# A change to a kernel

A Trainium2 kernel in Tile. Each change is traced through the code before it is run; then its result is given, and at the end why.

## The inputs

From the reference program:

~~~python
D_MODEL = 1024
BATCH = 1
SEQ = 1024
DEPTH = 1
N_MEM = 256
EPS = 1e-6
NEG_INF = -1e30
D_FF = 2816
N_HEADS_A = 8
D_QK = 64
D_V = 64
Q_LORA = 256
KV_LORA = 256
N_IDX = 4
D_IDX = 64
TOPK_MAX = 256
Q_BLOCK = 128
CONV_CH = 512
CONV_WIDTH = 31
N_HEADS_M = 4
D_HEAD_M = 128
N_BRANCH = 3
SPLITS = (Q_LORA, KV_LORA, D_IDX, N_IDX, 2 * CONV_CH, N_HEADS_M * D_HEAD_M, N_BRANCH * D_MODEL)
D_IN = sum(SPLITS)
kernel_name = "hybrid_dsa_conformer_memory_block"
_drawn_inputs = setup_inputs
def setup_inputs(seed: int = 0) -> dict:
    key = jax.random.key(seed)
    ks = iter(jax.random.split(key, 40))
    def dense(shape, fan_in):
        return jax.random.normal(next(ks), (DEPTH,) + shape, jnp.float32) * (fan_in ** -0.5)
    def gain(n):
        return 1.0 + 0.02 * jax.random.normal(next(ks), (DEPTH, n), jnp.float32)
    def bias(n):
        return 0.02 * jax.random.normal(next(ks), (DEPTH, n), jnp.float32)
    x = jax.random.normal(next(ks), (BATCH, SEQ, D_MODEL), jnp.float32)
    mem = jax.random.normal(next(ks), (BATCH, N_MEM, D_MODEL), jnp.float32)
    return {
        "x": x, "mem": mem,
        "ffn1_pre_g": gain(D_MODEL), "ffn1_post_g": gain(D_MODEL),
        "ffn1_w_gu": dense((D_MODEL, 2 * D_FF), D_MODEL), "ffn1_w_down": dense((D_FF, D_MODEL), D_FF),
        "mix_pre_g": gain(D_MODEL), "mix_post_g": gain(D_MODEL),
        "w_in": dense((D_MODEL, D_IN), D_MODEL),
        "q_norm_g": gain(Q_LORA), "kv_norm_g": gain(KV_LORA),
        "w_uq": dense((Q_LORA, N_HEADS_A * D_QK), Q_LORA),
        "w_uk": dense((KV_LORA, N_HEADS_A, D_QK), KV_LORA),
        "w_uv": dense((KV_LORA, N_HEADS_A, D_V), KV_LORA),
        "w_idx_q": dense((Q_LORA, N_IDX * D_IDX), Q_LORA),
        "idx_ln_g": gain(D_IDX), "idx_ln_b": bias(D_IDX),
        "w_dsa_o": dense((N_HEADS_A * D_V, D_MODEL), N_HEADS_A * D_V),
        "w_dw": dense((CONV_WIDTH, CONV_CH), CONV_WIDTH), "b_dw": bias(CONV_CH),
        "conv_ln_g": gain(CONV_CH), "conv_ln_b": bias(CONV_CH),
        "w_conv_out": dense((CONV_CH, D_MODEL), CONV_CH),
        "mem_norm_g": gain(D_MODEL),
        "w_mem_kv": dense((D_MODEL, 2 * N_HEADS_M * D_HEAD_M), D_MODEL),
        "w_mem_o": dense((N_HEADS_M * D_HEAD_M, D_MODEL), N_HEADS_M * D_HEAD_M),
        "w_out": dense((D_MODEL, D_MODEL), D_MODEL),
        "ffn2_pre_g": gain(D_MODEL), "ffn2_post_g": gain(D_MODEL),
        "ffn2_w_gu": dense((D_MODEL, 2 * D_FF), D_MODEL), "ffn2_w_down": dense((D_FF, D_MODEL), D_FF),
    }
def setup_inputs(seed=0):
    import zlib
    import numpy as np
    out = dict(_drawn_inputs(seed))
    spreads = {}
    factors = {'ffn1_pre_g': 2.982,
     'ffn1_post_g': 4.151,
     'mix_post_g': 11.235,
     'q_norm_g': 4.911,
     'kv_norm_g': 8.0,
     'idx_ln_g': 5.5,
     'idx_ln_b': 5.389,
     'conv_ln_g': 29.592,
     'conv_ln_b': 34.56,
     'mem_norm_g': 8.0,
     'ffn2_pre_g': 23.153,
     'ffn2_post_g': 33.824,
     'b_dw': 5.812}
    for name, (base, spread) in spreads.items():
        noise = np.random.default_rng([zlib.crc32(name.encode()), seed]).standard_normal(out[name].shape)
        drawn = base * np.exp(spread * noise) if base else spread * noise
        out[name] = __import__('jax').numpy.asarray(drawn.astype(out[name].dtype))
    for name, factor in factors.items():
        out[name] = (out[name] * factor).astype(out[name].dtype)
    return out
~~~

## The kernel

This version passes the check below.

~~~python
from collections import deque
from contextlib import ExitStack
import concourse.bass as bass
import concourse.tile as tile
from concourse import mybir
from concourse.masks import make_identity
F32 = mybir.dt.float32
F32R = mybir.dt.float32r
BF16 = mybir.dt.bfloat16
I32 = mybir.dt.int32
AF = mybir.ActivationFunctionType
OP = mybir.AluOpType
AX = mybir.AxisListType
PSUM = bass.MemoryType.PSUM
P = 128
T = 1024
D = 1024
NT = T // P
KT = D // P
FF = 2816
NF = FF // P
NMEM = 256
EPS = 1e-6
NEG = -1e30
TOPK = 256
SLOTS = 50
C_U, C_QM, C_G = 580, 1604, 2116
H_A, DH = 8, 64
TAPS = 31
FIRST = TOPK // P
FILL_E = 0.7
FILL_M = 1.7
FILL_A = (0.7, 0.7)
LATE = 3
AHEAD = 3
ON_ACT = (1, 2, 3, 5)
SEL = list(range(FIRST, NT))
class Kern:
    def __init__(self, ctx, tc, A, out):
        self.tc, self.nc, self.A, self.out = tc, tc.nc, A, out
        nc = self.nc
        self.const = ctx.enter_context(tc.tile_pool(name="const", bufs=1))
        self.small = ctx.enter_context(tc.tile_pool(name="small", bufs=4))
        self.R = ctx.enter_context(tc.tile_pool(name="blocks", bufs=1))
        ps = ctx.enter_context(tc.tile_pool(name="psum", bufs=1, space=PSUM))
        self.free_slots, self.owner, self.rings = deque(range(SLOTS)), {}, {}
        self.pt = ps.tile([P, 8, 512], F32, name="banks")
        self.ident = self.const.tile([P, P], F32, name="ident")
        make_identity(nc, self.ident)
        self.S = {}
        dram = lambda name, shape, dt=F32: tc.dram_tile(shape, dt, name=name)
        self.x1 = dram("x1_spill", [T, D])
        self.x2 = dram("x2_spill", [T, D])
        self.sig = dram("gate_spill", [3, KT, P, T])
        self.qk = dram("qk_spill", [8, 2, P, T])
        self.vs = dram("v_spill", [NT, P, 1024])
        self.qm = dram("qm_spill", [4, P, T])
        self.mkv = dram("mkv_spill", [2, P, T])
        self.br = dram("branch_spill", [4, 2, P, T])
    def blk(self, name, shape, dt=F32):
        i = self.free_slots.popleft()
        t = self.R.tile(list(shape), dt, name=name, tag=f"s{i}")
        self.owner[id(t)] = (i, t)
        return t
    def free(self, *tiles, first=False):
        for t in tiles:
            if isinstance(t, (list, tuple)):
                self.free(*t, first=first)
            elif t is not None:
                (self.free_slots.appendleft if first else self.free_slots.append)(self.owner.pop(id(t))[0])
    def ring(self, **kw):
        for name, k in kw.items():
            self.rings[name] = deque(self.free_slots.popleft() for _ in range(k))
    def drop(self, *names, first=False):
        for n in names:
            (self.free_slots.extendleft if first else self.free_slots.extend)(self.rings.pop(n))
    def rt(self, ring, name, shape, dt=F32):
        q = self.rings[ring]
        i = q.popleft()
        q.append(i)
        return self.R.tile(list(shape), dt, name=name, tag=f"s{i}")
    def sm(self, name, n, dt=F32, bufs=4):
        return self.small.tile([P, n], dt, name=name, tag=name, bufs=bufs)
    def junk(self, shape, e="a"):
        n = shape[-1] if len(shape) == 2 else shape[1] * shape[2]
        j = self.small.tile([P, 1024], BF16, name="junk" + e, tag="junk" + e, bufs=1)[:, :n]
        return j if len(shape) == 2 else j.rearrange("p (a b) -> p a b", a=shape[1])
    def banks(self, **kw):
        self.bk = {n: deque(v) for n, v in kw.items()}
    def bank(self, group):
        q = self.bk[group]
        i = q.popleft()
        q.append(i)
        return self.pt[:, i] if isinstance(i, int) else self.pt[:, i[0]:i[0] + len(i)]
    def split(self, hi, lo, raw):
        self.nc.scalar.activation(hi, raw, AF.Copy)
        self.nc.vector.tensor_sub(lo, raw, hi.bitcast(F32))
    def weight(self, name, src, shape, ring="w", raw="wr"):
        raw = self.rt(raw, name + "r", shape)
        self.nc.sync.dma_start(raw, src)
        if ring:
            hi, lo = self.rt(ring, name + "h", shape, F32R), self.rt(ring, name + "l", shape, F32R)
        else:
            hi, lo = self.blk(name + "h", shape, F32R), self.blk(name + "l", shape, F32R)
        self.split(hi, lo, raw)
        return hi, lo
    def mm3(self, out, a, b, start, stop):
        mm = self.nc.tensor.matmul
        self.first = mm(out, a[0], b[0], start=start, stop=False)
        mm(out, a[0], b[1], start=False, stop=False)
        return mm(out, a[1], b[0], start=False, stop=stop)
    def bcast(self, name, *vecs):
        t = self.blk(name, [P, 1024])
        o = 0
        for v in vecs:
            n = v.shape[0]
            self.nc.sync.dma_start(t[:, o:o + n], v[None, :].to_broadcast([P, n]))
            o += n
        return t
    def rstd(self, ss, n, name):
        nc = self.nc
        w = ss.shape[1]
        v = self.sm(name + "v", w)
        nc.vector.tensor_scalar(v, ss, 1.0 / n, EPS, op0=OP.mult, op1=OP.add)
        nc.scalar.activation(v, v, AF.Sqrt)
        r = self.sm(name + "i", w)
        nc.vector.reciprocal(r, v)
        return r
    def rms(self, x, n, name="rn"):
        ss = self.sm(name + "s", 1)
        self.nc.scalar.activation(self.junk(x.shape), x, AF.Square, accum_out=ss)
        return self.rstd(ss, n, name)
    def norm_T(self, *a):
        self.run(self.norm_then_T(*a))
    def norm_then_T(self, x, g, xh, xl, col, kk, tp_group):
        nc = self.nc
        r = self.rms(x, D)
        xn = self.rt("xt", "xn", [P, D])
        nc.vector.scalar_tensor_tensor(xn, x, r, g, op0=OP.mult, op1=OP.mult)
        self.filled = None
        yield
        for k in range(0, KT, 4):
            tp = self.bank(tp_group).rearrange("p (a b) -> p a b", a=4)
            for q in range(4):
                tr = nc.tensor.transpose(tp[:, q], xn[:, (k + q) * P:(k + q + 1) * P], self.ident)
                if k == q == 0:
                    self.behind(tr, self.filled)
            for q in range(0, 4, kk):
                b = (k + q) // kk
                self.split(xh[b][:, :, col:col + P], xl[b][:, :, col:col + P], tp[:, q:q + kk])
    def new_x(self):
        return [[self.blk("xh", [P, 2, 512], F32R) for _ in range(4)],
                [self.blk("xl", [P, 2, 512], F32R) for _ in range(4)]]
    def xs(self, X, c, k, lo=0, n=512):
        return tuple(X[c][s][k // 2][:, k % 2, lo:lo + n] for s in range(2))
    def post(self, t, y, gpost, c, resid, dest):
        nc = self.nc
        xo = self.rt("xt", "xres", [P, D])
        nc.sync.dma_start(xo, resid[t * P:(t + 1) * P])
        r = self.rms(y, D)
        t1 = y if len(y.shape) == 2 else self.rt("xt", "t1", [P, D])
        t1v = t1 if len(y.shape) == 2 else t1.rearrange("p (a b) -> p a b", a=2)
        gv = gpost if len(y.shape) == 2 else gpost.rearrange("p (a b) -> p a b", a=2)
        nc.vector.scalar_tensor_tensor(t1v, y, r, gv, op0=OP.mult, op1=OP.mult)
        nc.vector.scalar_tensor_tensor(xo, t1, c, xo, op0=OP.mult, op1=OP.add)
        nc.sync.dma_start(dest[t * P:(t + 1) * P], xo)
        return xo
    def ffn(self, X, w_gu, w_dn, done, xt):
        nc = self.nc
        self.banks(two=[(0, 1), (2, 3)], one=[4, 5, 6, 7])
        self.ring(h=4, sg=2)
        y = [self.blk("y", [P, D]) for _ in range(NT)]
        late = []
        def down(t, parts, j):
            s = slice((t % 4) * P, (t % 4 + 1) * P)
            for c in range(2):
                cs = slice(c * 512, c * 512 + 512)
                py = self.bank("one")
                for z, (hT, wd) in enumerate(parts):
                    h = hT[t // 4]
                    self.mm3(py, (h[:, 0, s], h[:, 1, s]), (wd[0][:, cs], wd[1][:, cs]), z == 0, z == len(parts) - 1)
                if j == 0:
                    nc.vector.tensor_copy(y[t][:, cs], py)
                else:
                    nc.vector.tensor_add(y[t][:, cs], py, y[t][:, cs])
        for j in range(NF):
            if j == NF - LATE:
                self.drop("h")
            w = [self.weight("w", w_gu[:, o + j * P:o + (j + 1) * P].rearrange("(k p) f -> p k f", p=P), [P, KT, P])
                 for o in (0, FF)]
            hT = []
            for c in range(2):
                pg = self.bank("two")
                for g in range(2):
                    for k in range(KT):
                        self.mm3(pg[:, g], (w[g][0][:, k], w[g][1][:, k]), self.xs(X, c, k), k == 0, k == KT - 1)
                sg = self.rt("sg", "sg", [P, 2, 512])
                nc.scalar.activation(sg[:, 0], pg[:, 0], AF.Silu)
                nc.vector.tensor_mul(sg[:, 1], pg[:, 1], sg[:, 0])
                h = self.rt("h", "h", [P, 2, 512], F32R) if j < NF - LATE else self.blk("h", [P, 2, 512], F32R)
                self.split(h[:, 0], h[:, 1], sg[:, 1])
                hT.append(h)
            wd = self.weight("wd", w_dn[j * P:(j + 1) * P], [P, D], "w" if j < NF - LATE else None)
            if j < NF - LATE:
                for t in range(NT):
                    down(t, [(hT, wd)], j)
            else:
                late.append((hT, wd))
        self.free(X, first=True)
        self.drop("sg", "w")
        self.ring(xt=xt)
        for t in range(NT):
            down(t, late, j)
            if t % 4 == 3:
                self.free([p[0][t // 4] for p in late])
            done(t, y[t])
        self.free([p[1] for p in late])
    def lat_in(self, X, t, W, per, n):
        pc = self.bank("pc")
        c, s = t // 4, (t % 4) * P
        for k in range(KT):
            w, q = W[k // per], k % per
            self.mm3(pc[:, :n], self.xs(X, c, k, s, P), (w[0][:, q], w[1][:, q]), k == 0, k == KT - 1)
        return pc
    def lat_out(self, n, t, tp):
        c, s = t // 4, (t % 4) * P
        if t % 4 == 0:
            self.S.setdefault(n, []).append((self.blk(n + "h", [P, 2, 512], F32R), self.blk(n + "l", [P, 2, 512], F32R)))
        hi, lo = self.S[n][c]
        tv = tp[:, :256].rearrange("p (a b) -> p a b", a=2)
        self.split(hi[:, :, s:s + P], lo[:, :, s:s + P], tv)
    def latents(self, X):
        nc, A, S = self.nc, self.A, self.S
        W = A["w_in"]
        w0 = [self.weight("w", W[k * P:(k + 4) * P, 0:256].rearrange("(k p) f -> p k f", p=P), [P, 4, 256], None, "wr2") for k in (0, 4)]
        gl = self.bcast("glat", A["q_norm_g"], A["kv_norm_g"])
        ln = self.const.tile([P, 2], F32, name="idxln")
        for s in range(2):
            nc.sync.dma_start(ln[s * 64:(s + 1) * 64, 0:1], A["idx_ln_g"][:, None])
            nc.sync.dma_start(ln[s * 64:(s + 1) * 64, 1:2], A["idx_ln_b"][:, None])
        S["widx"] = self.const.tile([P, NT, 4], F32, name="widx")
        self.ring(cn=2)
        for t in range(NT):
            pc = self.lat_in(X, t, w0, 4, 256)
            r = self.rms(pc[:, :256], 256, "lq")
            cn = self.rt("cn", "cn", [P, 512])
            nc.vector.scalar_tensor_tensor(cn[:, :256], pc[:, :256], r, gl[:, :256], op0=OP.mult, op1=OP.mult)
            tp = self.bank("tpc")
            for q in range(2):
                nc.tensor.transpose(tp[:, q * P:(q + 1) * P], cn[:, q * P:(q + 1) * P], self.ident)
            self.lat_out("cq", t, tp)
            yield 2.8
        self.free(w0)
        w1 = [self.weight("w", W[k * P:(k + n) * P, 256:580].rearrange("(k p) f -> p k f", p=P), [P, n, 324], None, "wr2")
              for k, n in ((0, 3), (3, 3), (6, 2))]
        S["ki"] = (self.blk("kih", [P, T], F32R), self.blk("kil", [P, T], F32R))
        for t in range(NT):
            pc = self.lat_in(X, t, w1, 3, 324)
            ki = pc[:, 256:320]
            st = self.sm("lst", 3)
            nc.scalar.activation(self.junk((P, 256)), pc[:, :256], AF.Square, accum_out=st[:, 0:1])
            nc.vector.tensor_scalar(self.junk((P, 64), "v"), ki, 1.0, None, op0=OP.mult, op1=OP.add, accum_out=st[:, 2:3])
            mu = self.sm("lmu", 2)
            nc.vector.tensor_scalar_mul(mu[:, 0:1], st[:, 2:3], -1.0 / 64)
            nc.vector.tensor_scalar_mul(mu[:, 1:2], st[:, 2:3], -2.0 / 64)
            nc.scalar.activation(self.junk((P, 64)), ki, AF.Square, bias=mu[:, 1:2], scale=2.0, accum_out=st[:, 1:2])
            r = self.rstd(st[:, 0:2], 256, "lat")
            cn = self.rt("cn", "cn", [P, 512])
            nc.vector.scalar_tensor_tensor(cn[:, :256], pc[:, :256], r[:, 0:1], gl[:, 256:512], op0=OP.mult, op1=OP.mult)
            for d in range(2):
                nc.vector.tensor_scalar(cn[:, 256 + 64 * d:320 + 64 * d], ki, mu[:, 0:1], r[:, 1:2], op0=OP.add, op1=OP.mult)
            nc.vector.tensor_scalar_mul(S["widx"][:, t], pc[:, 320:324], 1.0 / 16)
            tp = self.bank("tpc")
            for q in range(3):
                nc.tensor.transpose(tp[:, q * P:(q + 1) * P], cn[:, q * P:(q + 1) * P], self.ident)
            self.lat_out("ckv", t, tp)
            ts = slice(t * P, (t + 1) * P)
            kn = cn[:, 384:512]
            nc.vector.tensor_scalar(kn, tp[:, 256:384], ln[:, 0:1], ln[:, 1:2], op0=OP.mult, op1=OP.add)
            self.split(S["ki"][0][:, ts], S["ki"][1][:, ts], kn)
            yield 3.7
        self.free(w1, gl)
        self.drop("cn")
    def proj64(self, w, m, C, c, group):
        pq = self.bank(group)
        for k in range(2):
            self.mm3(pq, (w[0][:, k, m * P:(m + 1) * P], w[1][:, k, m * P:(m + 1) * P]),
                     (C[c][0][:, k], C[c][1][:, k]), k == 0, k == 1)
        return pq
    def index_q(self):
        nc, A, S = self.nc, self.A, self.S
        w = self.weight("wiq", A["w_idx_q"].rearrange("(k p) f -> p k f", p=P), [P, 2, 256], None, "wr2")
        qi = S["qi"] = [self.blk("qi", [P, T], F32R) for _ in range(4)]
        for c in range(2):
            for m in range(2):
                pq = self.proj64(w, m, S["cq"], c, "one")
                cs = slice(c * 512, c * 512 + 512)
                for e in range(2):
                    a, b = (slice(0, 64), slice(64, P)) if e == 0 else (slice(64, P), slice(0, 64))
                    q = qi[2 * m + e]
                    nc.scalar.activation(q[a, cs], pq[a], AF.Copy)
                    nc.vector.tensor_sub(q[b, cs], pq[a], q[a, cs].bitcast(F32))
        self.free(w)
    def scores(self):
        nc, S = self.nc, self.S
        qi = S["qi"]
        self.ring(rl=2)
        sc = S["sc"] = []
        for i in SEL:
            n = (i + 1) * P
            ng = 1 if n <= 512 else 2
            s = self.blk("sc", [P, n])
            for h in range(4):
                pl = self.bank("two")[:, :ng, :n // ng]
                for a in range(ng):
                    for z in range(2):
                        nc.tensor.matmul(pl[:, a], qi[h][:, i * P:(i + 1) * P],
                                         S["ki"][z][:, a * (n // ng):(a + 1) * (n // ng)], start=z == 0, stop=z == 1)
                rl = self.rt("rl", "rl", [P, n])
                nc.scalar.activation(rl.rearrange("p (a b) -> p a b", a=ng), pl, AF.Relu)
                wh = S["widx"][:, i, h:h + 1]
                if h == 0:
                    nc.vector.tensor_scalar_mul(s, rl, wh)
                else:
                    nc.vector.scalar_tensor_tensor(s, rl, wh, s, op0=OP.mult, op1=OP.add)
            self.causal(s[:, i * P:])
            sc.append(s)
            yield 2.6
        self.drop("rl")
        self.free(qi, S["ki"])
    def causal(self, d):
        self.nc.gpsimd.affine_select(out=d, in_=d, compare_op=OP.is_ge, fill=NEG, base=0, pattern=[[-1, P]], channel_multiplier=1)
    def topk(self):
        nc, S = self.nc, self.S
        V = nc.vector
        sc = S["sc"]
        ns = [(i + 1) * P for i in SEL]
        m = len(SEL)
        on_act = set(ON_ACT)
        cst = lambda name, dt=F32, w=m: self.const.tile([P, w], dt, name="tk_" + name)
        order = [q for q in range(m) if q not in on_act] + sorted(on_act)
        nv = m - len(on_act)
        col = {q: z for z, q in enumerate(order)}
        ka, kb, nn = cst("ka"), cst("kb"), cst("nn")
        for q, n in enumerate(ns):
            z = col[q]
            V.memset(ka[:, z:z + 1], float(n - TOPK + 1))
            V.memset(kb[:, z:z + 1], float(2 * TOPK - 1 - n))
            V.memset(nn[:, z:z + 1], float(n))
        cnt, kth, goal, sg, ge, gi = cst("cnt"), cst("kth"), cst("goal"), cst("sg"), cst("ge"), cst("gi", I32)
        thr, cand, neg, zero = cst("thr"), cst("cand"), cst("neg"), cst("zero")
        def count(q, thr_ap, op):
            V.tensor_scalar(self.junk((P, ns[q]), "v"), sc[q], thr_ap, None, op0=op, op1=OP.add, accum_out=cnt[:, col[q]:col[q] + 1])
        def signs(q, bias, scale):
            z = col[q]
            nc.scalar.activation(self.junk((P, ns[q])), sc[q], AF.Sign, bias=bias[:, z:z + 1], scale=scale, accum_out=cnt[:, z:z + 1])
        V.memset(zero, 0.0)
        for q in range(m):
            signs(q, zero, 1.0)
        V.tensor_add(cnt, cnt, nn)
        V.tensor_scalar(ge, cnt, 2.0 * TOPK, None, op0=OP.is_ge)
        V.tensor_scalar(sg, ge, 2.0, -1.0, op0=OP.mult, op1=OP.add)
        V.tensor_mul(kth, ge, kb)
        V.tensor_add(kth, kth, ka)
        V.tensor_copy(goal[:, :nv], kth[:, :nv])
        V.scalar_tensor_tensor(goal[:, nv:], kth[:, nv:], 2.0, nn[:, nv:], op0=OP.mult, op1=OP.subtract)
        for q in order[:nv]:
            V.tensor_scalar_mul(sc[q], sc[q], sg[:, col[q]:col[q] + 1])
        V.memset(thr, 0.0)
        ti, ci, ni = thr.bitcast(I32), cand.bitcast(I32), neg.bitcast(I32)
        for b in range(30, -1, -1):
            V.tensor_scalar(ni[:, nv:], ti[:, nv:], (1 << b) - (1 << 31), None, op0=OP.bitwise_or)
            V.tensor_scalar(ci[:, :nv], ti[:, :nv], 1 << b, None, op0=OP.bitwise_or)
            for q in order:
                if q in on_act:
                    signs(q, neg, sg[:, col[q]:col[q] + 1])
                else:
                    count(q, cand[:, col[q]:col[q] + 1], OP.is_ge)
            V.tensor_tensor(gi, cnt, goal, op=OP.is_ge)
            V.scalar_tensor_tensor(ti, gi, b, ti, op0=OP.logical_shift_left, op1=OP.bitwise_or)
        lo, hi, cy = cst("lo", I32), cst("hi", I32), cst("cy", I32)
        V.tensor_scalar(lo, ti, 0xFFFF, None, op0=OP.bitwise_and)
        V.tensor_scalar(lo, lo, 1, None, op0=OP.add)
        V.tensor_scalar(hi, ti, 16, None, op0=OP.logical_shift_right)
        V.tensor_scalar(cy, lo, 16, None, op0=OP.logical_shift_right)
        V.tensor_tensor(hi, hi, cy, op=OP.add)
        V.tensor_scalar(lo, lo, 0xFFFF, None, op0=OP.bitwise_and)
        V.scalar_tensor_tensor(ci, hi, 16, lo, op0=OP.logical_shift_left, op1=OP.bitwise_or)
        for q in order:
            V.tensor_scalar_mul(sc[q], sc[q], sg[:, col[q]:col[q] + 1])
        for q in order[nv:]:
            count(q, cand[:, col[q]:col[q] + 1], OP.is_ge)
            V.tensor_scalar_mul(sc[q], sc[q], sg[:, col[q]:col[q] + 1])
        V.tensor_tensor(gi[:, nv:], cnt[:, nv:], kth[:, nv:], op=OP.is_ge)
        V.copy_predicated(thr[:, nv:], gi[:, nv:], cand[:, nv:])
        V.tensor_mul(thr, thr, sg)
        V.tensor_scalar_mul(neg, thr, -1.0)
        room = cst("room")
        mask = S["mask"]
        self.ring(tk=2)
        for q in order:
            n = ns[q]
            i, z = SEL[q], col[q]
            t, c, r = (x[:, z:z + 1] for x in (thr, cnt, room))
            signs(q, neg, 1.0)
            e = self.rt("tk", "eq", [P, 2, 1024], BF16)
            eq, sl = e[:, 0, :n], e[:, 1, :n]
            V.tensor_scalar(eq, sc[q], t, None, op0=OP.is_equal)
            pre = self.rt("tk", "pre", [P, n])
            V.tensor_tensor_scan(pre, eq, eq, 0.0, op0=OP.add, op1=OP.bypass)
            V.tensor_sub(r, pre[:, n - 1:], c)
            V.tensor_scalar(r, r, 0.5, TOPK - 0.5 * n, op0=OP.mult, op1=OP.add)
            V.scalar_tensor_tensor(eq, pre, r, eq, op0=OP.is_le, op1=OP.mult)
            V.scalar_tensor_tensor(sl, sc[q], t, eq, op0=OP.is_gt, op1=OP.add)
            V.tensor_scalar(mask[i], sl, -1.0, -NEG, op0=OP.add, op1=OP.mult)
            self.causal(mask[i][:, i * P:])
        self.drop("tk")
        self.free(sc)
    def masks(self):
        nc, S = self.nc, self.S
        packs = S["packs"] = [self.blk("mask", [P, 2048], BF16) for _ in range(3)]
        S["mask"] = [packs[q][:, o:o + (i + 1) * P] for i, (q, o) in enumerate(
            [(0, 0), (0, 128), (0, 384), (0, 768), (0, 1280), (1, 0), (1, 768), (2, 0)])]
        for i in range(FIRST):
            nc.gpsimd.memset(S["mask"][i], 0.0)
            self.causal(S["mask"][i][:, i * P:])
    def proj_w(self, col):
        return self.weight("w", self.A["w_in"][:, col:col + P].rearrange("(k p) f -> p k f", p=P), [P, KT, P])
    def proj(self, X, w, c):
        pp = self.bank("fl")
        for k in range(KT):
            self.filled = self.mm3(pp, (w[0][:, k], w[1][:, k]), self.xs(X, c, k), k == 0, k == KT - 1)
        return pp
    def stored(self, X, col, dest, fn):
        nc = self.nc
        w = self.proj_w(col)
        s = self.rt("st", "st", [P, 2, 512])
        yield
        for c in range(2):
            nc.scalar.activation(s[:, c], self.proj(X, w, c), fn)
            if c == 0:
                yield
        nc.sync.dma_start(dest, s.rearrange("p a b -> p (a b)"))
    def run(self, gen):
        for _ in gen:
            pass
    def gate(self, X, b, f):
        self.run(self.stored(X, C_G + b * D + f * P, self.sig[b, f], AF.Sigmoid))
    def mem_q(self, X, h):
        return self.stored(X, C_QM + h * P, self.qm[h], AF.Copy)
    def glu(self, X, m):
        nc = self.nc
        s = self.rt("st", "sgu", [P, 2, 512])
        t = self.blk("u", [P, T])
        w = self.proj_w(C_U + 512 + m * P)
        for c in range(2):
            nc.scalar.activation(s[:, c], self.proj(X, w, c), AF.Sigmoid)
        w = self.proj_w(C_U + m * P)
        for c in range(2):
            nc.vector.tensor_mul(t[:, c * 512:c * 512 + 512], self.proj(X, w, c), s[:, c])
        return t
    def conv_consts(self):
        nc, A = self.nc, self.A
        raw = self.blk("taps", [P, 512])
        nc.sync.dma_start(raw[:TAPS], A["w_dw"])
        for q, n in enumerate(("b_dw", "conv_ln_g", "conv_ln_b")):
            nc.sync.dma_start(raw[TAPS + q:TAPS + q + 1], A[n][None, :])
        self.cc = self.const.tile([P, 4, TAPS + 3], F32, name="convc")
        tp = self.pt[:, 7].rearrange("p (a b) -> p a b", a=4)
        for m in range(4):
            nc.tensor.transpose(tp[:, m, :TAPS + 3], raw[:TAPS + 3, m * P:(m + 1) * P], self.ident[:TAPS + 3, :TAPS + 3])
        nc.vector.tensor_copy(self.cc, tp[:, :, :TAPS + 3])
        self.free(raw)
    def conv(self, m, u):
        nc = self.nc
        a = self.blk("acc", [P, T])
        nc.vector.tensor_scalar(a, u, self.cc[:, m, TAPS - 1:TAPS], self.cc[:, m, TAPS:TAPS + 1], op0=OP.mult, op1=OP.add)
        for j in range(TAPS - 2, -1, -1):
            s = TAPS - 1 - j
            nc.vector.scalar_tensor_tensor(a[:, s:], u[:, :T - s], self.cc[:, m, j:j + 1], a[:, s:], op0=OP.mult, op1=OP.add)
        self.free(u, first=True)
        return a
    def conv_norm(self, acc):
        nc = self.nc
        yt = [self.blk("yt", [P, 2, 512]) for _ in range(4)]
        st = self.const.tile([P, 3, NT], F32, name="cnst")
        y = lambda t: yt[t // 2][:, t % 2]
        for t in range(NT):
            tp = self.bank("cn")
            for m in range(4):
                nc.tensor.transpose(tp[:, m * P:(m + 1) * P], acc[m][:, t * P:(t + 1) * P], self.ident)
            nc.vector.tensor_scalar(y(t), tp, 1.0, None, op0=OP.mult, op1=OP.add, accum_out=st[:, 0, t:t + 1])
            nc.vector.tensor_scalar_mul(st[:, 1, t:t + 1], st[:, 0, t:t + 1], -1.0 / 512)
            nc.scalar.activation(self.junk((P, 512)), y(t), AF.Square, bias=st[:, 1, t:t + 1], accum_out=st[:, 2, t:t + 1])
        self.free(acc)
        r = self.rstd(st[:, 2], 512, "cn")
        yield
        cb = [(self.blk("cbh", [P, T], F32R), self.blk("cbl", [P, T], F32R)) for _ in range(4)]
        for c in range(2):
            for t in range(4 * c, 4 * c + 4):
                nc.vector.tensor_scalar(y(t), y(t), st[:, 1, t:t + 1], r[:, t:t + 1], op0=OP.add, op1=OP.mult)
            for m in range(4):
                tq = self.bank("cn")
                for t in range(4):
                    nc.tensor.transpose(tq[:, t * P:(t + 1) * P], y(4 * c + t)[:, m * P:(m + 1) * P], self.ident)
                z = self.rt("wr", "z", [P, 512])
                nc.scalar.activation(z, tq, AF.Silu, scale=self.cc[:, m, TAPS + 1:TAPS + 2], bias=self.cc[:, m, TAPS + 2:TAPS + 3])
                cs = slice(c * 512, c * 512 + 512)
                self.split(cb[m][0][:, cs], cb[m][1][:, cs], z)
        self.free(yt)
        yield cb
    def mem_kv(self):
        nc, A, S = self.nc, self.A, self.S
        xs = []
        for t in range(NMEM // P):
            x = self.rt("xt", "mx", [P, D])
            nc.sync.dma_start(x, A["mem"][t * P:(t + 1) * P])
            xs.append(x)
            if t == 0:
                g = self.bcast("gm", A["mem_norm_g"])
        mh = [self.blk("mh", [P, 4, NMEM], F32R) for _ in range(2)]
        ml = [self.blk("ml", [P, 4, NMEM], F32R) for _ in range(2)]
        for t in range(NMEM // P):
            self.norm_T(xs[t], g, mh, ml, t * P, 4, "tp")
        m = lambda k, lo=0, n=NMEM: (mh[k // 4][:, k % 4, lo:lo + n], ml[k // 4][:, k % 4, lo:lo + n])
        W = A["w_mem_kv"]
        o = self.blk("mk", [P, 4, NMEM])
        for h in range(4):
            w = self.weight("w", W[:, h * P:(h + 1) * P].rearrange("(k p) f -> p k f", p=P), [P, KT, P])
            pk = self.bank("fl")[:, :NMEM]
            for k in range(KT):
                self.mm3(pk, (w[0][:, k], w[1][:, k]), m(k), k == 0, k == KT - 1)
            nc.scalar.activation(o[:, h], pk, AF.Copy)
        nc.sync.dma_start(self.mkv[0], o.rearrange("p a b -> p (a b)"))
        v = self.blk("mv", [P, 2, 512])
        pv = [self.bank("fl"), self.bank("fl")]
        for k2 in range(KT // 2):
            w = self.weight("w", W[k2 * 256:(k2 + 1) * 256, 512:].rearrange("(k p) f -> p k f", p=P), [P, 2, 512])
            for t in range(2):
                for q in range(2):
                    k = k2 * 2 + q
                    self.mm3(pv[t], m(k, t * P, P), (w[0][:, q], w[1][:, q]), k == 0, k == KT - 1)
        for t in range(2):
            nc.scalar.activation(v[:, t], pv[t], AF.Copy)
        nc.sync.dma_start(self.mkv[1], v.rearrange("p a b -> p (a b)"))
        self.free(mh, ml, g, o, v)
    def mem_attn(self):
        nc, S = self.nc, self.S
        K = self.weight("mk", self.mkv[0].rearrange("p (a b) -> p a b", a=4), [P, 4, NMEM], None, "wr2")
        V = self.weight("mv", self.mkv[1].rearrange("p (a b) -> p a b", a=2), [P, 2, 512], None, "wr2")
        sc = 128 ** -0.5
        self.ring(mq=2, pm=2, pT=2, st2=1)
        self.filled = None
        def scores(h, c):
            raw = self.rt("wr2", "qmr", [P, 512])
            nc.sync.dma_start(raw, self.qm[h, :, c * 512:c * 512 + 512])
            q = self.rt("mq", "mq", [P, 2, 512], F32R)
            self.split(q[:, 0], q[:, 1], raw)
            p = self.rt("pm", "pm", [P, 4, NMEM])
            sm = self.sm("msm", 4)
            mx = self.sm("mmx", 4)
            for t2 in range(2):
                ps = self.bank("ms").rearrange("p (a b) -> p a b", a=2)
                for e in range(2):
                    ts = slice((2 * t2 + e) * P, (2 * t2 + e + 1) * P)
                    self.mm3(ps[:, e], (q[:, 0, ts], q[:, 1, ts]), (K[0][:, h], K[1][:, h]), True, True)
                es = slice(2 * t2, 2 * t2 + 2)
                nc.vector.reduce_max(mx[:, es], ps, axis=AX.X)
                nc.vector.tensor_scalar_mul(mx[:, es], mx[:, es], -sc)
                for e in range(2):
                    t = 2 * t2 + e
                    nc.scalar.activation(p[:, t], ps[:, e], AF.Exp, bias=mx[:, t:t + 1], scale=sc, accum_out=sm[:, t:t + 1])
            nc.vector.reciprocal(sm, sm)
            for t in range(4):
                nc.gpsimd.tensor_scalar(p[:, t], p[:, t], sm[:, t:t + 1], 1.0, op0=OP.mult, op1=OP.mult)
            return h, c, p
        def values(h, c, p):
            hs = slice(h * P, (h + 1) * P)
            po = self.bank("mo")
            pTs = []
            for mt in range(2):
                tp = self.bank("mt")
                for t in range(4):
                    tr = nc.tensor.transpose(tp[:, t * P:(t + 1) * P], p[:, t, mt * P:(mt + 1) * P], self.ident)
                    if mt == t == 0:
                        self.behind(tr, self.filled)
                pT = self.rt("pT", "pT", [P, 2, 512], F32R)
                self.split(pT[:, 0], pT[:, 1], tp)
                pTs.append(pT)
            yield 1.0
            for mt in range(2):
                mm = self.mm3(po, (V[0][:, mt, hs], V[1][:, mt, hs]), (pTs[mt][:, 0], pTs[mt][:, 1]), mt == 0, mt == 1)
                if mt == 0:
                    self.behind(self.first, self.filled)
            o = self.rt("st2", "ost", [P, 2, 512], F32R)
            self.split(o[:, 0], o[:, 1], po)
            for r in range(2):
                nc.sync.dma_start(self.br[h, r, :, c * 512:c * 512 + 512], o[:, r].bitcast(F32))
        prev = None
        for h in range(4):
            for c in range(2):
                cur = scores(h, c)
                yield 1.2
                if prev:
                    yield from values(*prev)
                    yield 1.3
                prev = cur
        yield from values(*prev)
        yield 1.3
        self.drop("mq", "pm", "pT", "st2")
        self.free(K, V)
    def qkv(self):
        nc, A, S = self.nc, self.A, self.S
        w = self.weight("wuv", A["w_uv"].rearrange("(k p) h d -> p k (h d)", p=P), [P, 2, 512], None, "wr2")
        self.ring(st2=2)
        for t in range(NT):
            s = self.rt("st2", "vst", [P, H_A, 2, DH], F32R)
            c, ts = t // 4, slice((t % 4) * P, (t % 4 + 1) * P)
            C = S["ckv"][c]
            pv = self.bank("one")
            for k in range(2):
                self.mm3(pv, (C[0][:, k, ts], C[1][:, k, ts]), (w[0][:, k], w[1][:, k]), k == 0, k == 1)
            self.split(s[:, :, 0], s[:, :, 1], pv.rearrange("p (h d) -> p h d", d=DH))
            nc.sync.dma_start(self.vs[t], s.rearrange("p h a d -> p (h a d)").bitcast(F32))
            yield 1.3
        for z, (n, pat, src) in enumerate((("w_uq", "(k p) f -> p k f", "cq"), ("w_uk", "(k p) h d -> p k (h d)", "ckv"))):
            self.free(w)
            w = self.weight("wu", A[n].rearrange(pat, p=P), [P, 2, 512], None, "wr2")
            for m in range(4):
                for c in range(2):
                    s = self.rt("st2", "qst", [P, 2, 512], F32R)
                    self.split(s[:, 0], s[:, 1], self.proj64(w, m, S[src], c, "one"))
                    for r in range(2):
                        nc.sync.dma_start(self.qk[4 * z + m, r, :, c * 512:c * 512 + 512], s[:, r].bitcast(F32))
                yield 2.6
        self.free(w, S["cq"], S["ckv"])
        self.drop("st2")
    def load_v(self, grp, c):
        nc = self.nc
        V = []
        for t2 in range(2 * c + 2):
            v = self.blk("v", [P, 8, P], F32R)
            nc.sync.dma_start(v.bitcast(F32).rearrange("p (t h) d -> p t (h d)", t=2),
                              self.vs[2 * t2:2 * t2 + 2, :, grp * 512:grp * 512 + 512].rearrange("t p c -> p t c"))
            V.append(v)
        return V
    def load_stack(self, dst, row, e, lo, hi):
        self.nc.sync.dma_start(dst.bitcast(F32), self.qk[row, :, e * 64:e * 64 + 64, lo:hi])
    def behind(self, ins, *before):
        for b in before:
            if b is not None:
                self.tc.add_manual_dep(ins.ins, b.ins.name, mybir.DependencyInfo(
                    mybir.DependencyClass.NoSync, mybir.DependencyReason.DATA), reason="order")
    def attn(self):
        nc, S = self.nc, self.S
        O = S["O"]
        prev = V = None
        self.filled = None
        for c in range(2):
            if c:
                self.banks(s=[(0, 1)], tp=[2, 3, 4], po=[5], fl=[6, 7])
            for h in range(H_A):
                e = h % 2
                if e == 0:
                    O.append(self.blk("O", [P, 2, 512], F32R))
                K = self.rt("qk", "K", [P, (4 * c + 4) * P], F32R)
                Q = self.rt("qk", "Q", [P, 2, 512], F32R)
                self.load_stack(K, 4 + h // 2, e, 0, (4 * c + 4) * P)
                self.load_stack(Q[:, 0], h // 2, e, c * 512, c * 512 + 512)
                for r in range(2):
                    nc.sync.dma_start(Q[r * 64:r * 64 + 64, 1].bitcast(F32),
                                      self.qk[h // 2, 1 - r, e * 64:e * 64 + 64, c * 512:c * 512 + 512])
                for g in range(2):
                    i0 = 4 * c + 2 * g
                    p, qk = self.weights_of(Q, K, i0)
                    yield (0.2 * i0 + 0.3) * FILL_A[i0 // 4]
                    if prev:
                        yield from self.weigh(*prev, qk)
                    if h % 4 == 0 and g == 0:
                        if V:
                            self.free(V)
                        V = self.load_v(h // 4, c)
                    prev = (h, g, i0, p, V, O[-1])
        yield from self.weigh(*prev, None)
        self.free(V)
    def weights_of(self, Q, K, i0):
        nc = self.nc
        sc = DH ** -0.5
        pair = []
        for i in (i0, i0 + 1):
            n = (i + 1) * P
            ng = 1 if n <= 512 else 2
            n2 = n // ng
            ps = self.bank("s")
            ps = (ps[:, None] if len(ps.shape) == 2 else ps)[:, :ng, :n2]
            for a in range(ng):
                for z in range(2):
                    mm = nc.tensor.matmul(ps[:, a], Q[:, z, i % 4 * P:(i % 4 + 1) * P], K[:, a * n2:(a + 1) * n2],
                                          start=z == 0, stop=z == 1)
            p = self.rt("p", "p", [P, n])
            mx = self.sm("amx", 1)
            nc.vector.tensor_tensor_reduce(out=p.rearrange("p (a b) -> p a b", a=ng), in0=ps,
                                           in1=self.S["mask"][i].rearrange("p (a b) -> p a b", a=ng), scale=-sc, scalar=3e38,
                                           op0=OP.add, op1=OP.min, accum_out=mx)
            sm = self.sm("asm", 1)
            nc.scalar.activation(p, p, AF.Exp, bias=mx, scale=-1.0, accum_out=sm)
            nc.vector.reciprocal(sm, sm)
            nc.vector.tensor_scalar_mul(p, p, sm)
            pair.append(p)
        return pair, mm
    def weigh(self, h, g, i0, pair, V, ob, qk):
        nc = self.nc
        if g == 0:
            self.po = self.bank("po")
        po = self.po
        todo = deque()
        first = True
        def values():
            nonlocal first
            pT, n, k2 = todo.popleft()
            for d in range(2):
                kt = 2 * k2 + d
                w = min(256, n - 256 * d)
                for z in (1, 0):
                    mm = nc.tensor.matmul(po[:, g * 256 + 256 - w:g * 256 + 256], V[k2][:, d * 4 + h % 4], pT[:, z, 256 * d:256 * d + w],
                                          start=kt == 0 and z == 1, stop=kt == i0 + 1 and z == 0)
                    if first:
                        self.behind(mm, self.filled)
                        first = False
        nb = i0 // 2 + 1
        for k2 in range(nb):
            tp = self.bank("tp")
            tiles = [(kt, r) for kt in (2 * k2, 2 * k2 + 1) for r in range(2) if kt <= i0 + r]
            for q, (kt, r) in enumerate(tiles):
                tr = nc.tensor.transpose(tp[:, q * P:(q + 1) * P], pair[r][:, kt * P:(kt + 1) * P], self.ident)
                if k2 == 0 and q == 0:
                    self.behind(tr, self.filled)
            n = len(tiles) * P
            pT = self.rt("pT", "pT", [P, 2, 512], F32R)
            self.split(pT[:, 0, :n], pT[:, 1, :n], tp[:, :n])
            todo.append((pT, n, k2))
            if k2 == min(nb, 3) - 1:
                yield 0.8 * min(nb, 3) * FILL_A[i0 // 4]
            if k2 >= 2:
                values()
        while todo:
            values()
        if g == 1:
            a = slice(h % 2 * 64, h % 2 * 64 + 64)
            o = self.rt("pT", "osum", [P, 2, 512])
            nc.scalar.activation(o[a, 0], po[64:], AF.Copy)
            nc.vector.tensor_add(o[a, 1], po[:64], o[a, 0])
            self.split(ob[a, 0], ob[a, 1], o[a, 1])
        yield 0.7 * nb * FILL_A[i0 // 4]
    def branch(self, get, w, b, halves=(0, 1), last=None, group="fl"):
        nc, part = self.nc, self.S["part"]
        lo, nh = halves[0] * 512, len(halves) * 512
        first = not part
        for f2 in range(KT // 2):
            wt = self.weight("wo", w[:, f2 * 256:(f2 + 1) * 256].rearrange("(k p) f -> p k f", p=P), [P, 4, 256])
            for q in range(2):
                f = 2 * f2 + q
                s = self.rt("st", "sigr", [P, nh])
                nc.sync.dma_start(s, self.sig[b, f, :, lo:lo + nh])
                if first:
                    part.append(self.blk("part", [P, T]))
                for c in halves:
                    py = self.bank(group)
                    cs = slice(c * 512 - lo, c * 512 - lo + 512)
                    pr = part[f][:, c * 512:c * 512 + 512]
                    for k in range(4):
                        self.filled = self.mm3(py, (wt[0][:, k, q * P:(q + 1) * P], wt[1][:, k, q * P:(q + 1) * P]), get(k, c), k == 0, k == 3)
                        if k == 1:
                            yield 1.3
                    nc.vector.tensor_mul(pr if first else s[:, cs], py, s[:, cs])
                    if last:
                        nc.gpsimd.tensor_add(s[:, cs], s[:, cs], pr)
                        mb = self.blk("mg", [P, 2, 512], F32R)
                        self.split(mb[:, 0], mb[:, 1], s[:, cs])
                        last[c].append(mb)
                    elif not first:
                        nc.gpsimd.tensor_add(pr, s[:, cs], pr)
                    if c != halves[-1]:
                        yield 1.3
                yield 1.3
    def mix(self, lead, fill, ratio):
        done = want = 0.0
        for cost in lead:
            want += cost * ratio
            while done < want:
                n = next(fill, None)
                if n is None:
                    break
                done += n
    def build(self):
        nc, A, S = self.nc, self.A, self.S
        warm = self.const.tile([P, 1], F32, name="warm")
        nc.vector.memset(warm, 1.0)
        nc.scalar.activation(warm, warm, AF.Sqrt)
        self.ring(wr=3, xt=6, w=9)
        self.banks(tp=[4, 5, 6, 7], fl=[0, 1, 2, 3])
        self.mem_kv()
        X = [self.new_x(), self.new_x()]
        g = None
        for t in range(NT):
            x = self.rt("xt", "x", [P, D])
            nc.sync.dma_start(x, A["x"][t * P:(t + 1) * P])
            g = g or self.bcast("gpre", A["ffn1_pre_g"])
            c = t // 4
            self.norm_T(x, g, X[c][0], X[c][1], (t % 4) * P, 2, "tp")
        self.free(g)
        self.drop("xt")
        G = {}
        X2 = [None, None]
        def head(t, y):
            if t == 0:
                G["post"] = self.bcast("gpost", A["ffn1_post_g"])
                G["pre"] = self.bcast("gpre", A["mix_pre_g"])
                self.banks(one=[4, 5], tp=[0, 1, 2, 3], fl=[6, 7])
                self.ring(w=2 * AHEAD, st=AHEAD)
                G["ahead"] = [self.mem_q(X2, h) for h in range(AHEAD)]
                for q in G["ahead"]:
                    next(q)
            c = t // 4
            if t % 4 == 0:
                X2[c] = self.new_x()
            x1 = self.post(t, y, G["post"], 0.5, A["x"], self.x1)
            self.free(y)
            self.norm_T(x1, G["pre"], X2[c][0], X2[c][1], (t % 4) * P, 2, "tp")
            if t == NT - 1:
                for q in G["ahead"]:
                    next(q)
        self.ffn(X, A["ffn1_w_gu"], A["ffn1_w_down"], head, 4)
        X = X2
        self.free(G["post"], G["pre"])
        self.drop("xt")
        for q in G["ahead"]:
            self.run(q)
        self.drop("w", "st")
        self.ring(w=4, st=2, acc=1, wr2=2)
        self.conv_consts()
        u, ends = [], []
        def early():
            yield from self.latents(X)
            self.index_q()
            yield 5.2
            yield from self.qkv()
            yield from self.scores()
        def heavy():
            for m in range(4):
                u.append(self.glu(X, m))
                yield 20.8
            for h in range(AHEAD, 4):
                self.run(self.mem_q(X, h))
                yield 10.4
            todo = [(b, f) for b in (0, 2, 1) for f in range(KT)]
            for b, f in todo[:-4]:
                self.gate(X, b, f)
                yield 10.4
            ends.extend(self.stored(X, C_G + b * D + f * P, self.sig[b, f], AF.Sigmoid) for b, f in todo[-4:])
            for e in ends[:2]:
                next(e)
            yield 0.0
        fill = heavy()
        self.banks(pc=[0, 1, 2], tpc=[3, 4], fl=[5, 6, 7], two=[(0, 1), (2, 3)], one=[3, 4])
        self.mix(early(), fill, FILL_E)
        self.banks(fl=[5, 6, 7], ms=[0, 1], mt=[2, 3], mo=[4])
        self.mix(self.mem_attn(), fill, FILL_M)
        self.drop("wr2")
        self.banks(fl=[4, 5, 6, 7])
        for _ in fill:
            pass
        self.masks()
        self.topk()
        self.drop("acc", first=True)
        acc = [self.conv(m, u[m]) for m in range(4)]
        self.banks(cn=[0, 1, 2, 3], fl=[4, 5, 6, 7])
        cn = self.conv_norm(acc)
        self.ring(qk=4)
        next(cn)
        for e in ends[:-2]:
            self.run(e)
        for _ in range(2):
            for e in ends[-2:]:
                next(e)
        self.free(X[0])
        cb = next(cn)
        self.ring(p=4, pT=3)
        for e in ends[-2:]:
            self.run(e)
        self.drop("w", "st", "wr")
        self.free(X[1])
        self.ring(wr=2, w=4, st=2)
        self.banks(s=[0, 1], tp=[2, 3, 4], po=[5], fl=[6, 7])
        M = [[], []]
        O = S["O"] = []
        S["part"] = []
        y_a = lambda c, group: self.branch(lambda k, c: (O[4 * c + k][:, 0], O[4 * c + k][:, 1]), A["w_dsa_o"], 0, (c,), M, group)
        def outputs():
            half = lambda B: lambda k, c: tuple(x[:, c * 512:c * 512 + 512] for x in B[k])
            yield from self.branch(half(cb), A["w_conv_out"], 1)
            self.free(*cb)
            om = [tuple(self.blk("om", [P, T], F32R) for _ in range(2)) for _ in range(4)]
            for h in range(4):
                for r in range(2):
                    nc.sync.dma_start(om[h][r].bitcast(F32), self.br[h, r])
            yield from self.branch(half(om), A["w_mem_o"], 2)
            self.free(*om)
            yield from y_a(0, "fl")
            self.free(O[:4])
        fill = outputs()
        self.mix(self.attn(), fill, 1.0)
        for _ in fill:
            pass
        self.drop("qk", "p", "pT", "wr", "st", "w")
        self.ring(wr=3, w=6, st=3)
        self.free(S["packs"])
        self.banks(two=[(0, 1), (2, 3)], tp=[4, 5, 6, 7], one=[4, 5, 6, 7])
        for _ in y_a(1, "one"):
            pass
        self.free(O[4:], S["part"])
        self.drop("w", "st")
        wo = [self.weight("wout", A["w_out"][k * P:(k + 1) * P], [P, D], None) for k in range(KT)]
        gpost = self.bcast("gpost", A["mix_post_g"])
        g = self.bcast("gpre", A["ffn2_pre_g"])
        self.ring(xt=4)
        X = [self.new_x(), None]
        nt = None
        for t in range(NT):
            c, s = t // 4, slice((t % 4) * P, (t % 4 + 1) * P)
            if t == 4:
                self.free(M[0])
                X[1] = self.new_x()
            py = self.bank("two")
            for k in range(KT):
                for n in range(2):
                    mb = M[c][k]
                    cs = slice(n * 512, n * 512 + 512)
                    self.filled = self.mm3(py[:, n], (mb[:, 0, s], mb[:, 1, s]), (wo[k][0][:, cs], wo[k][1][:, cs]), k == 0, k == KT - 1)
            if nt:
                self.run(nt)
            x2 = self.post(t, py, gpost, 1.0, self.x1, self.x2)
            nt = self.norm_then_T(x2, g, X[c][0], X[c][1], (t % 4) * P, 2, "tp")
            next(nt)
        self.run(nt)
        self.free(M[1], wo, g, gpost)
        self.drop("xt")
        self.ring(w=9)
        def tail(t, y):
            if t == 0:
                G["post"] = self.bcast("gpost", A["ffn2_post_g"])
            self.post(t, y, G["post"], 0.5, self.x2, self.out)
        self.ffn(X, A["ffn2_w_gu"], A["ffn2_w_down"], tail, 6)
_SHAPES = {
    "x": (T, D), "mem": (NMEM, D), "ffn1_pre_g": (D,), "ffn1_post_g": (D,), "ffn1_w_gu": (D, 2 * FF), "ffn1_w_down": (FF, D),
    "mix_pre_g": (D,), "mix_post_g": (D,), "w_in": (D, 5188), "q_norm_g": (256,), "kv_norm_g": (256,), "w_uq": (256, 512),
    "w_uk": (256, 8, 64), "w_uv": (256, 8, 64), "w_idx_q": (256, 256), "idx_ln_g": (64,), "idx_ln_b": (64,), "w_dsa_o": (512, D),
    "w_dw": (TAPS, 512), "b_dw": (512,), "conv_ln_g": (512,), "conv_ln_b": (512,), "w_conv_out": (512, D), "mem_norm_g": (D,),
    "w_mem_kv": (D, D), "w_mem_o": (512, D), "w_out": (D, D), "ffn2_pre_g": (D,), "ffn2_post_g": (D,), "ffn2_w_gu": (D, 2 * FF),
    "ffn2_w_down": (FF, D),
}
def emit(tc, A, out):
    with ExitStack() as ctx:
        Kern(ctx, tc, A, out).build()
def kernel(**inputs):
    import numpy as _np
    import concourse.bacc as _bacc
    from concourse.bass_utils import run_bass_kernel_spmd as _run
    nc = _bacc.Bacc("TRN2", target_bir_lowering=False, num_devices=1)
    arrays, A = {}, {}
    for name, shape in _SHAPES.items():
        a = _np.ascontiguousarray(_np.asarray(inputs[name]).reshape(shape))
        arrays[f"in_{name}"] = a
        A[name] = nc.dram_tensor(f"in_{name}", shape, F32, kind="ExternalInput").ap()
    out = nc.dram_tensor("out_0", (T, D), F32, kind="ExternalOutput").ap()
    with tile.TileContext(nc) as tc:
        emit(tc, A, out)
    r = _run(nc, [arrays], core_ids=[0])
    return r.results[0]["out_0"].reshape(1, T, D)
~~~

## The check

Each version is built for the chip and then run in the instruction-level simulator with its race detector on. The run must end, and the outputs must be finite and agree with the reference within bounds. A version can fail by a data race, a semaphore race, a deadlock, NaN or inf, wrong values, a read of memory that it has not written, or a refusal by the build. The simulator fills memory that was never written with NaN and refuses most reads of bytes that still belong to an earlier tile. Tile gives a tile its slot at its first write; tiles of one tag take their slots in the order in which the code first writes them, while other ready work may be reordered; a deadlock over slots is found when the kernel is built.

## Change 1, to the kernel above

~~~diff
--- before.py
+++ after.py
@@ -7,6 +7,7 @@
 F32 = mybir.dt.float32
 F32R = mybir.dt.float32r
 BF16 = mybir.dt.bfloat16
+F16 = mybir.dt.float16
 I32 = mybir.dt.int32
 AF = mybir.ActivationFunctionType
 OP = mybir.AluOpType
@@ -640,12 +641,12 @@
         V = []
         for t2 in range(2 * c + 2):
             v = self.blk("v", [P, 8, P], F32R)
-            nc.sync.dma_start(v.bitcast(F32).rearrange("p (t h) d -> p t (h d)", t=2),
+            nc.gpsimd.dma_start(v.bitcast(F32).rearrange("p (t h) d -> p t (h d)", t=2),
                               self.vs[2 * t2:2 * t2 + 2, :, grp * 512:grp * 512 + 512].rearrange("t p c -> p t c"))
             V.append(v)
         return V
     def load_stack(self, dst, row, e, lo, hi):
-        self.nc.sync.dma_start(dst.bitcast(F32), self.qk[row, :, e * 64:e * 64 + 64, lo:hi])
+        self.nc.gpsimd.dma_start(dst.bitcast(F32), self.qk[row, :, e * 64:e * 64 + 64, lo:hi])
     def behind(self, ins, *before):
         for b in before:
             if b is not None:
@@ -668,7 +669,7 @@
                 self.load_stack(K, 4 + h // 2, e, 0, (4 * c + 4) * P)
                 self.load_stack(Q[:, 0], h // 2, e, c * 512, c * 512 + 512)
                 for r in range(2):
-                    nc.sync.dma_start(Q[r * 64:r * 64 + 64, 1].bitcast(F32),
+                    nc.gpsimd.dma_start(Q[r * 64:r * 64 + 64, 1].bitcast(F32),
                                       self.qk[h // 2, 1 - r, e * 64:e * 64 + 64, c * 512:c * 512 + 512])
                 for g in range(2):
                     i0 = 4 * c + 2 * g
@@ -783,6 +784,17 @@
                     if c != halves[-1]:
                         yield 1.3
                 yield 1.3
+    def warm_up(self):
+        nc = self.nc
+        w = self.blk("warm", [P, 2, 512], F16)
+        a, b = w[:, 0], w[:, 1]
+        nc.vector.memset(a, 0.5)
+        nc.vector.memset(b, 0.25)
+        for i in range(12):
+            nc.tensor.matmul(self.pt[:, 6], (a, b)[i % 2][:, :P], b, start=True, stop=True)
+        for i in range(12):
+            nc.tensor.matmul(self.pt[:, 7, :256], (a, b)[i % 2][:, :P], b[:, :256], start=True, stop=True)
+        self.free(w)
     def mix(self, lead, fill, ratio):
         done = want = 0.0
         for cost in lead:
@@ -799,6 +811,7 @@
         nc.scalar.activation(warm, warm, AF.Sqrt)
         self.ring(wr=3, xt=6, w=9)
         self.banks(tp=[4, 5, 6, 7], fl=[0, 1, 2, 3])
+        self.warm_up()
         self.mem_kv()
         X = [self.new_x(), self.new_x()]
         g = None
~~~

### Trace

1. The hunks in order.
 - `F16 = mybir.dt.float16`: a new module name.
 - `load_v`: the load of each `v` block from `self.vs` moves from `nc.sync` to `nc.gpsimd`.
 - `load_stack`: the loads of K and Q[:, 0] from `self.qk` move to `nc.gpsimd`.
 - `attn`: the two half loads of Q[:, 1] move to `nc.gpsimd`.
 - `warm_up`: a new method. It takes one block slot, tile "warm" [P, 2, 512] F16, issues two memsets, 12 matmuls into bank 6 and 12 into bank 7 (256 columns), then frees the slot.
 - `build`: calls `self.warm_up()` after the rings and before `mem_kv`.

2. Name check. `self.blk("warm", [P, 2, 512], F16)` uses the module-level F16, defined before the class. `blk` passes the dtype to `R.tile`. In `build` a const-pool tile is also named "warm", with default tag or name "warm" in pool const; the new one has tag `s{i}` in pool blocks. Could two tiles of one name collide? The code already makes many tiles of one name ("y" eight times, "xh" and "wh" often, and "gpre" in several phases), and the two here lie in separate pools under separate tags. No collision follows.

3. Slots. SLOTS is 50. `ring(wr=3, xt=6, w=9)` takes 0 to 17, so `warm_up` pops slot 18 and `free` appends 18 at the end of the deque. Before the change `mem_kv` took 18 for `g`, then 19, 20 for mh, and so on; now it takes 19 onward, with 18 behind 49. The count of free slots at each point is unchanged, since the block is freed before `mem_kv` starts. Only the rotation of names shifts.

4. Does the shifted rotation change a slot's size? Each tag's slot is the maximum over its tiles. Tiles in blocks are at most [P, 1024] F32 = 4096 bytes: `[P, 2, 512]` F32R is 4096, `[P, 2048]` BF16 is 4096, `[P, 8, P]` is 4096. Weights `[P, KT, P]` are 4096, and `[P, 3, 324]` is 3888. The warm tile is 2 x 512 x 2 = 2048 bytes. So a tag never exceeds 4096 bytes and 50 slots total at most 204800 bytes. Every tag probably reached 4096 already: is there one whose maximum was smaller before? The first ffn phase alone uses X (16), y (8), h (4), sg (2), wr (3), w (9), full 4096-byte blocks on 42 slots, and the rest are cycled later. The worst case is 50 x 4096, 200 KiB.

5. Total of SBUF at that worst case. Small pool: junka and junkv are 2048 bytes each = 4096; the sm tiles have 1 to 4 columns, 4 bufs each. With padding as Tile pads (32 x 128B, that is 32 bytes per partition), the sm names are rns, rnv, rni, lqs, lqv, lqi, lst, lmu, latv, lati, cnv, cni, msm, mmx, amx, asm: 16 x 4 x 32 = 2048. Const: ident 512, idxln 32, widx 128, convc 544, cnst 96, warm 32, topk about 19 x 32 = 608. Sum is about 204800 + 4096 + 2048 + 1952 = 212896 bytes. The usable size is about 208 KiB = 212992 by the Trainium skill's SBUF page. Hardly any margin is left at this count, so each slot's earlier size matters.

6. The topk tiles counted: ka, kb, nn, cnt, kth, goal, sg, ge, gi, thr, cand, neg, zero, lo, hi, cy, room = 17, so 17 x 32 = 544. Const is then 512 + 32 + 128 + 544 + 96 + 32 + 544 = 1888, and the total 212832, with hardly any margin under about 208 KiB. Did every slot already reach 4096? In the passing kernel slots 0 to 17 reach it through the rings (wr, xt, w). In the first build phase, 18 to 49 go to g, mh (4 x 256 x 4 = 4096), ml, mk, mv, then X takes 16 more, gpre, y and others. `mem_kv` takes 18 to 24, X takes 25 to 40, gpre 41, and after `drop("xt")` the ring h=4, sg=2 takes 42 to 47, y takes 48, 49 and others, all at 4096. So all 50 were already 4096 in the passing version, and none can grow. The sum does not change.

7. F16 operands. `memset(a, 0.5)` and `memset(b, 0.25)` on VectorE write SBUF fp16. `matmul(self.pt[:, 6], (a, b)[i % 2][:, :P], b, start=True, stop=True)`: stationary fp16 [128, 128], moving fp16 [128, 512], output fp32 512 columns = one 2 KiB bank. Both operands are 2-byte; none is mixed with F32R. K = 128, within the array. The second loop writes 256 columns of bank 7. Does the build demand a low-precision allowance? The accumulation is fp32 in PSUM, and each matmul is a group of its own. Existing BF16 outputs, such as `junk`, pass through VectorE and ScalarE without such a permit. The outputs lie inside pt [P, 8, 512].

8. Reads before writes. a is fully written by the first memset, b by the second; for i = 0 lhsT is a[:, :128], for i = 1 b[:, :128], rhs always b. Every byte read is written before. Tile's tracking makes the matmuls wait on the memsets.

9. PSUM neighbours: banks 6 and 7. The next users are transposes from `norm_T(xs[t], ..., "tp")` with tp = 4, 5, 6, 7: the first takes 4, 5, the second 6, 7. They write on TensorE after the warm matmuls in queue order; PE matmuls complete in program order, as the skill states for TensorE. Could the scheduler reorder them? Overlapping writes within one tile pt carry WAW dependencies, so a transpose into 6 stays after. A transpose is an fp32 write with its own start, and four of them overwrite 4 x 128 columns, the whole bank. No engine reads banks 6 or 7 between. Values left are 64 x const, finite, and bank 7 columns 256 to 511 are overwritten by transposes before any read.

10. Slot release. Slot 18's warm tile is released after its accessors, the last matmul. Its next owner comes when the deque reaches 18 again. In `mem_kv` 19 to 25 are taken; then X takes 26 to 41, gpre 42; then 43 to 49 and 18 go to h, sg and y. Order in first writes follows code order: matmuls first, the later tile afterwards. No cycle: the warm tile depends on two memsets alone.

11. Now the rotation shift through later phases with `appendleft` and `extendleft`. Could an order over slots deadlock? Each tile's owner is freed in Python only after its accessors were emitted, so a later tile waits only on earlier-emitted instructions, with one exception: `behind` edges and interleaved generators. `behind(tr, self.filled)` points from a later instruction to an earlier one: `self.filled` is set by an `mm3` already emitted. Thus all edges run backwards in emission order. One hazard is rings, where reuse before the last access could occur, yet ring sizes and order are unchanged. Allocation still cannot pop from an empty deque, as counts are the same.

12. Gpsimd DMA. `nc.gpsimd.dma_start(v.bitcast(F32).rearrange("p (t h) d -> p t (h d)", t=2), ...)`: source and destination are both F32 after bitcast, and vs is a F32 dram tile, so no cast. The destination steps partitions by dim 0 only: p, t, 512 contiguous. No transpose argument. SWDGE permits plain copies. Descriptors: 128 x 2 rows of 2048 bytes, 256 runs per v; the ring carveout is 16 KiB per partition. Does one DMA overflow it? The 128-partition 1 MiB example emits 288 descriptors, so 256 pairs is of that scale.

13. K: destination [P, 512 or 1024], source `self.qk[row, :, e*64:e*64+64, lo:hi]` of shape [2, 64, n], three dims against two. That shape pairing was used on sync; the same builder method takes it, and its elements run in equal order: r outer, partition r*64 + j. Is it accepted on SWDGE? Engine choice of k depends on the slowest dims: 2 and 128, k = 2, correct though slow. The printed code shows no rule by engine on shape pairing.

14. Ordering of these loads. Writers of qk and vs are sync DMAs in `qkv`; a gpsimd load is on another queue. DRAM tiles come from `tc.dram_tile`, so Tile tracks RAW and puts a wait on the issuing queue. The skill warns queues give no order, and completion semaphores do; Tile generates them. Writes to Q[:, 0] and Q halves are disjoint and separately tracked.

15. Pool order: `attn` gpsimd also runs `tensor_add` of `branch` and DMA triggers. A load waiting for a ring slot "qk" holds up Pool's `tensor_add(pr, ...)` if queued behind. The load for head h+1's K waits for head h-1's K matmuls, emitted earlier; those wait on PE progress, whose earlier matmuls may depend indirectly on Pool adds emitted earlier. If the scheduler keeps dependency order in one list, no cycle exists. Pool writing descriptors while DVE holds the shared port costs time only.

16. Weighing. The riskiest new accesses are the gpsimd loads of K, Q and V from spills written through sync, closed by `dram = lambda ... tc.dram_tile(...)` tracking and equal F32 dtypes. The warm matmuls close at the two memsets and at the whole-bank overwrites. Slot growth closes at step 6. No certain fault remains, so the forecast is that the version passes; residual risk lies in a SWDGE build limit and in slot rotation.

Verdict before the run: it passes the check (chance of passing: 85 in 100).

### Result

The version passed the check. It also gave the right result on a Trainium2 chip.

## Why change 1 passed

A near version was refused by the build:

~~~text
ValueError: Not enough space for pool "blocks" with 200 kb per partition, max_allocated=0 in MemoryType.SB. There was 198 kb per partition left
  Pool allocated at kernel.py:45
  line 988, in kernel: emit(tc, A, out)
  line 974, in emit: with ExitStack() as ctx:
~~~

From that version to this one:

~~~diff
--- before.py
+++ after.py
@@ -787,5 +787,6 @@
     def warm_up(self):
         nc = self.nc
-        a, b = (self.const.tile([P, 512], F16, name=n) for n in ("warma", "warmb"))
+        w = self.blk("warm", [P, 2, 512], F16)
+        a, b = w[:, 0], w[:, 1]
         nc.vector.memset(a, 0.5)
         nc.vector.memset(b, 0.25)
@@ -794,4 +795,5 @@
         for i in range(12):
             nc.tensor.matmul(self.pt[:, 7, :256], (a, b)[i % 2][:, :P], b[:, :256], start=True, stop=True)
+        self.free(w)
     def mix(self, lead, fill, ratio):
         done = want = 0.0
~~~

The tightest point is SBUF space. The blocks pool already reserves `SLOTS = 50` slots of 4096 bytes, 204800 bytes, the message's 200 kb. With the trace's counts for the small pool (4096 + 2048 bytes) and for const (1888), the sum is 212832, with hardly any margin under the about 208 KiB that the Trainium skill's SBUF page leaves usable.

`w = self.blk("warm", [P, 2, 512], F16)` keeps it right: it borrows an already paid slot (2048 of 4096 bytes) and `self.free(w)` returns it before `mem_kv`, so no pool grows.

The near version put "warma" and "warmb" in `self.const`, 1024 bytes each. That makes const 2048 bytes larger: about 208 KiB minus 10080 bytes leaves about 198 KiB, and the message says just that: 200 kb wanted, 198 kb left. The deciding rule is the build's space check, stated by the message.

The other risk, the moved loads, is closed by matching F32 types on both sides through `.bitcast(F32)`, so there is no cast or transpose, and by `tc.dram_tile` spills, whose reads Tile orders behind the writes. The warm matmuls are closed by both memsets and by the transposes that overwrite banks 6 and 7.

The trace in hindsight. Steps 3 to 6 decided it: the warm tile takes an existing 4096-byte slot, so the sum stays 212832.

Step 5, "the sm tiles have 1 to 4 columns": cnv and cni have 8, because `self.rstd(st[:, 2], 512, "cn")` passes NT columns. At 32 bytes they leave the sum as it was. Step 9, "64 x const": the last matmul, i = 11, gives 128 x 0.25 x 0.25 = 8. Step 12, "256 pairs is of that scale": 288 descriptors are 144 pairs, 128 of them data, so one v load has twice the data pairs.

The result settles the doubts of steps 12 and 13 about the Pool queue taking these loads, and the slot rotation of step 11, in the simulator and on the chip. Step 13's k = 2 is not shown by any run.

To carry over. When a scratch tile is added to a kernel whose pools fill SBUF almost to the last byte, check whether it takes an existing slot of a large enough tag or enlarges a pool, and add up the pools in bytes.
